# A change to a kernel

A Trainium2 kernel in raw Bass. Each change is traced through the code before it is run; then its result is given, and at the end why.

## The inputs

From the reference program:

~~~python
D_MODEL = 1024
BATCH = 1
SEQ = 512
DEPTH = 1
DEC_BATCH = 1
DEC_SEQ = 512
PAST_LEN = 128
MIX_WIDTH = D_MODEL
MLA_WIDTH = MIX_WIDTH // 2
POOL_WIDTH = MIX_WIDTH - MLA_WIDTH
N_HEADS = 8
QK_NOPE_DIM = 64
QK_ROPE_DIM = 32
QK_HEAD_DIM = QK_NOPE_DIM + QK_ROPE_DIM
V_HEAD_DIM = MLA_WIDTH // N_HEADS
Q_LORA_RANK = D_MODEL // 4
KV_LORA_RANK = D_MODEL // 8
ROPE_THETA = 10000.0
Q_BLOCK = 128
POOL_WINDOWS = (2, 4, 8, 16)
N_POOL_GROUPS = len(POOL_WINDOWS)
POOL_GROUP_DIM = POOL_WIDTH // N_POOL_GROUPS
IN_WIDTH = Q_LORA_RANK + KV_LORA_RANK + QK_ROPE_DIM + POOL_WIDTH
D_FF = 2816
CONV_WIDTH = 3
PLE_DIM = 256
EPS = 1e-6
kernel_name = 'hybrid_mla_pool_encoder'
_drawn_inputs = setup_inputs
def setup_inputs(seed: int = 0) -> dict:
    key = jax.random.key(seed)
    ks = jax.random.split(key, 24)
    f32 = jnp.float32
    def nrm(k, shape, fan_in):
        return jax.random.normal(k, shape, f32) * (fan_in ** -0.5)
    def gain(k, shape):
        return 1.0 + 0.05 * jax.random.normal(k, shape, f32)
    L = DEPTH
    return {
        'x_prompt': jax.random.normal(ks[0], (BATCH, SEQ, D_MODEL), f32),
        'x_sample': jax.random.normal(ks[1], (DEC_BATCH, DEC_SEQ, D_MODEL), f32),
        'p_prompt': jax.random.normal(ks[2], (DEPTH, BATCH, SEQ, PLE_DIM), f32),
        'p_sample': jax.random.normal(ks[3], (DEPTH, DEC_BATCH, DEC_SEQ, PLE_DIM), f32),
        'norm1': gain(ks[4], (L, D_MODEL)),
        'w_in': nrm(ks[5], (L, D_MODEL, IN_WIDTH), D_MODEL),
        'q_a_norm': gain(ks[6], (L, Q_LORA_RANK)),
        'w_q_b': nrm(ks[7], (L, Q_LORA_RANK, N_HEADS, QK_HEAD_DIM), Q_LORA_RANK),
        'kv_a_norm': gain(ks[8], (L, KV_LORA_RANK)),
        'w_kv_b': nrm(ks[9], (L, KV_LORA_RANK, N_HEADS, QK_NOPE_DIM + V_HEAD_DIM), KV_LORA_RANK),
        'pool_w': nrm(ks[10], (L, N_POOL_GROUPS, POOL_GROUP_DIM, POOL_GROUP_DIM), POOL_GROUP_DIM),
        'pool_scale': gain(ks[11], (L, POOL_WIDTH)),
        'w_out': nrm(ks[12], (L, MIX_WIDTH, D_MODEL), MIX_WIDTH),
        'norm2': gain(ks[13], (L, D_MODEL)),
        'w_up': nrm(ks[14], (L, D_MODEL, 2 * D_FF), D_MODEL),
        'conv_w': nrm(ks[15], (L, CONV_WIDTH, 2 * D_FF), CONV_WIDTH),
        'conv_b': 0.02 * jax.random.normal(ks[16], (L, 2 * D_FF), f32),
        'w_down': nrm(ks[17], (L, D_FF, D_MODEL), D_FF),
        'norm3': gain(ks[18], (L, D_MODEL)),
        'w_ple_gate': nrm(ks[19], (L, D_MODEL, D_MODEL), D_MODEL),
        'b_ple_gate': 0.02 * jax.random.normal(ks[20], (L, D_MODEL), f32),
        'w_ple_proj': nrm(ks[21], (L, PLE_DIM, D_MODEL), PLE_DIM),
        'final_norm': gain(ks[22], (D_MODEL,)),
    }
def setup_inputs(seed=0):
    import zlib
    import numpy as np
    out = dict(_drawn_inputs(seed))
    spreads = {}
    factors = {'q_a_norm': 8.0,
     'kv_a_norm': 8.0,
     'conv_b': 18.047,
     'norm3': 200.0,
     'b_ple_gate': 200.0,
     'pool_scale': 8.0,
     'norm2': 6.879,
     'p_prompt': 2.794,
     'p_sample': 2.796,
     'w_ple_gate': 3.976,
     'w_ple_proj': 2.785}
    for name, (base, spread) in spreads.items():
        noise = np.random.default_rng([zlib.crc32(name.encode()), seed]).standard_normal(out[name].shape)
        drawn = base * np.exp(spread * noise) if base else spread * noise
        out[name] = __import__('jax').numpy.asarray(drawn.astype(out[name].dtype))
    for name, factor in factors.items():
        out[name] = (out[name] * factor).astype(out[name].dtype)
    return out
~~~

## The kernel

This version passes the check below. Parts that the changes do not touch are left out, as marked.

~~~python
from contextlib import ExitStack
import numpy as np
import concourse.bass as bass
from concourse import mybir
F32 = mybir.dt.float32
F32R = mybir.dt.float32r
ACT = mybir.ActivationFunctionType
ALU = mybir.AluOpType
AX_X = mybir.AxisListType.X
P = 128
D = 1024
S = 512
NSEQ = 2
KT = D // P
TT = S // P
Q_RANK, KV_RANK, ROPE, NOPE, V_DIM, HEADS = 256, 128, 32, 64, 64, 8
HEAD = NOPE + ROPE
POOL_WINDOWS = (2, 4, 8, 16)
PAD = 8
UB = S + 2 * PAD
FF = 2816
FT = FF // P
NPAIR = FT // 2
EPS = 1e-6
LINE = 16
N1 = 4 * 2 * FT
N2, N3, GQ = N1 + KT, N1 + 2 * KT, N1 + 3 * KT
GKV, PSC, BG = GQ + 2, GQ + 3, GQ + 7
NPAR = BG + KT
T_IN, T_POOL, T_ATT, T_OUT = 0, 6, 9, 17
POOL_TILE = {3: 2, 2: 3, 1: 4, 0: 7}
MIX_BANK = (6, 7, 4, 5, 6, 7, 6, 7)
T_UP = T_OUT + NSEQ * KT
T_DN = T_UP
NU = 7 * NPAIR
T_GATE = T_DN + NU
DN_G = (0, None, 2, None, None, 1, None)
DN_S = (None, 1, None, 2, 0, None, 3)
DN_W = ((0, 0), None, (1, 0), None, None, None, (1, 1))
DN_T = (None, 3, None, 1, 0, 2, None)
DN_FRESH = (0, 1, 4)
DN_ADD = ((1, 4), (1, 0), (0, 4), (0, 4), (0, 0), (1, 4))
X3 = tuple((s, b + m) for s, b in ((1, 0), (0, 4), (0, 0), (1, 4)) for m in range(4))
X3_AT = {v: j for j, v in enumerate(X3)}
# ... lines 45 to 50 stand in the diff
UP_SLOT = {"1": 0, "6": 1, "5": 2, "2": 3, "7": 0, "3": 1, "4": 2}
UP_COUNT = {"2": 1, "1": 2, "6": 3, "5": 4, "7": 5, "3": 6, "4": 7}
ENTRY = ("1", "5", "6", "2", "7", "3", "4")
PIECE = {"1": 0, "2": 4, "b": 8, "3": 12, "5": 16, "6": 20, "7": 24, "4": 28}
WHOLE_DONE = (1, 2, 4, 8)
def encoder(nc, x, p_in, w, y, consts):
    with ExitStack() as ctx:
        def sb(name, shape, dt=F32):
            return ctx.enter_context(nc.sbuf_tensor(name, shape, dt))
        def sem(name):
            return ctx.enter_context(nc.semaphore(name))
        par = sb("par", [P, LINE * -(-NPAR // LINE)])
        XT = sb("XT", [P, NSEQ * KT * S])
        XH = sb("XH", [P, NSEQ, KT, S], F32R)
        XL = sb("XL", [P, NSEQ, KT, S], F32R)
        XS = (1, 0)
        xt = XT[:, :].rearrange("p (s k t) -> p s k t", s=NSEQ, k=KT)
        R = sb("R", [P, NSEQ, S])
        ident = sb("ident", [P, P])
        ones = sb("ones", [P, P])
        WR = sb("WR", [P, 2, KT, P])
        WH = sb("WH", [P, 2, KT, P], F32R)
        WL = sb("WL", [P, 2, KT, P], F32R)
        diag = sb("diag", [P, TT, P])
        edge = sb("edge", [P, 4, 2 * PAD])
        V_COL, R_COL, SSX, NB, FS, FV, FR, HALF, CP = 0, 40, 80, 88, 100, 116, 124, 132, 140
        RS, RC = FS, FV
        col = sb("col", [P, LINE * -(-(CP + 32) // LINE)])
        SF = sb("SF", [P, LINE * -(-5124 // LINE)])
        with ExitStack() as tail:
            TL = tail.enter_context(nc.sbuf_tensor("TL", [P, 14 * D], F32))
        GHL = sb("GHL", [P, 2, 2, NSEQ, S], F32R)
        WDHL = sb("WDHL", [P, 2, 2, D], F32R)
        CHL = sb("CHL", [P, 2, 3, NSEQ, S], F32R)
        RB = sb("RB", [P, S])
        xtok = [v.rearrange("p (a d) -> p a d", a=TT) for v in (SF[:, 0:TT * D], TL[:, 0:TT * D])]
        prow = XT[:, 4096 - 512:4096].rearrange("p (a d) -> p a d", a=4)
        SQ = SF[:, 0:1024].rearrange("p (s t) -> p s t", s=NSEQ)
        SQT = SF[:, 1024:1536]
        ub = SF[:, 1540:1540 + 2 * UB].rearrange("p (s t) -> p s t", s=NSEQ)
# ... lines 91 to 93 left out
        PD = XT[:, 0:4096].rearrange("p (s g t) -> p s g t", s=NSEQ, g=4)
        cs = XT[:, 4096:7168].rearrange("p (c s t) -> p c s t", c=3, s=NSEQ)
# ... lines 96 to 98 left out
        QF = R
# ... lines 100 to 108 left out
        SG = SF[:, 0:2048].rearrange("p (f s t) -> p f s t", f=2, s=NSEQ)
        CV = SF[:, 2048:3072].rearrange("p (s t) -> p s t", s=NSEQ)
# ... lines 111 to 115 left out
        def s1_buf(f):
            return (RB[:, :], R[:, 1, :])[f].rearrange("p (k m) -> p k m", k=4)
        S2 = R[:, 0, :].rearrange("p (k m) -> p k m", k=4)
# ... lines 119 to 143 left out
        ptok = TL[:, 8 * D:10 * D].rearrange("p (s t d) -> p s t d", s=NSEQ, t=TT)
# ... lines 145 to 149 left out
        PH, PL = (CHL[:, :, :, :, :].rearrange("p a c s t -> p (a c s t)")[:, b * D:(b + 2) * D].rearrange("p (k s t) -> p k s t", k=2, s=NSEQ)
# ... lines 151 to 154 left out
        xt_dram = nc.dram_tensor("xt_scratch", (P, NSEQ * KT * S), F32, kind="Internal").ap()
# ... lines 156 to 162 left out
        x_in, wd_in, g_in = lane_in, lane_in[:4], lane_in[4:]
# ... lines 164 to 175 left out
        x_tr, x_hi, x_split, x_sq = sem("x_tr"), sem("x_hi"), sem("x_split"), sem("x_sq")
# ... lines 177 to 182 left out
        chain, diff_ready = ([sem(f"{n}{s}") for s in range(NSEQ)] for n in ("window_steps", "diff_ready"))
# ... lines 184 to 214 left out
        def unit_done(n):
            p, k = divmod(n, NPAIR)
# ... lines 217 to 258 left out
        def windows(eng, g, s, steps, fused):
# ... lines 260 to 266 left out
            for k in range(g + 1):
                left, right = (1, 0) if k == 0 else (1 << (k - 1), 1 << (k - 1))
                lo, hi = lo + left, hi - right
                if g == 0:
                    done(eng.tensor_tensor(mean_u, u[:, PAD - 1:PAD + S - 1], u[:, PAD:PAD + S], ALU.add))
# ... lines 272 to 274 left out
                done(eng.tensor_tensor(nxt[:, lo:hi], cur[:, lo - left:hi - left], cur[:, lo + right:hi + right], ALU.add))
# ... lines 276 to 278 left out
            e0, e1 = (col[:, CP + 2 * PAD * s + PAD * e:CP + 2 * PAD * s + PAD * (e + 1)] for e in range(2))
            done(eng.tensor_tensor(e0, mid[:, 0:PAD], edge[:, g, 0:PAD], ALU.mult))
            done(eng.tensor_tensor(e1, mid[:, S - PAD:S], edge[:, g, PAD:2 * PAD], ALU.mult))
            eng.wait_ge(chain[s], steps)
            if fused:
                done(eng.scalar_tensor_tensor(mean_u, mid, 1.0 / POOL_WINDOWS[g], u[:, PAD:PAD + S],
                                              ALU.mult, ALU.subtract))
            else:
                done(eng.tensor_scalar(mean_u, mid, 1.0 / POOL_WINDOWS[g], 1.0, ALU.mult, ALU.mult))
                eng.wait_ge(chain[s], steps)
                done(eng.tensor_tensor(mean_u, mean_u, u[:, PAD:PAD + S], ALU.subtract))
            eng.wait_ge(chain[s], steps)
            eng.tensor_tensor(PD[:, s, g, 0:PAD], e0, u[:, PAD:2 * PAD], ALU.subtract)
            eng.tensor_tensor(PD[:, s, g, S - PAD:S], e1, u[:, S:S + PAD], ALU.subtract).then_inc(diff_ready[s], 1)
            eng.wait_ge(diff_ready[s], 4 - g)
            return steps
        def wtile(v):
            return v.rearrange("(k p) m -> p k m", p=P)
        @block.sync
        def _(sp):
            sp.dma_start(ident[:, :], consts["ident"]).then_inc(ident_in, 16)
            cols_in = [320, 256, 416 + 3 * P, 416 + 2 * P, 416 + P, 0, None, 128, 416]
            def load_x(s, q):
                cols = slice(q * 2 * P, (q + 1) * 2 * P)
                sp.dma_start(xtok[s][:, :, cols], x[s].rearrange("(t p) d -> p t d", p=P)[:, :, cols]).then_inc(x_in[s * TT + q], 16)
            def first_in(n):
                sp.dma_start(WR[:, n, :, :], wtile(w["w_in"][:, cols_in[n]:cols_in[n] + P])).then_inc(win_in[n], 16)
            load_x(0, 0)
            load_x(0, 1)
            first_in(0)
            load_x(0, 2)
            load_x(0, 3)
            load_x(1, 0)
            load_x(1, 1)
            first_in(1)
            load_x(1, 2)
            load_x(1, 3)
            def load_in(n):
# ... lines 317 to 323 stand in the diff
            sp.wait_ge(x_split, 2 * KT)
            load_in(3)
            for h in (1, 0):
                sp.dma_start(xt_dram[:, h * 4096:(h + 1) * 4096], XT[:, h * 4096:(h + 1) * 4096]).then_inc(xt_spilled[h], 16)
            for n in range(4, T_POOL):
                load_in(n)
            sp.wait_ge(w_lo, T_POOL - 1)
            sp.dma_start(WR[:, slot(T_POOL), 5:8, :], w["pool_w"][1:4].rearrange("g c d -> c g d")).then_inc(poolw_in, 16)
            for n in range(T_POOL + 1, T_ATT):
                load_in(n)
            sp.wait_ge(w_lo, T_ATT - 1)
            sp.dma_start(WR[:, slot(T_ATT), 4:5, :], w["pool_w"][0:1].rearrange("g c d -> c g d")).then_inc(poolw_in, 16)
            for k in range(2):
                sp.dma_start(WR[:, slot(T_ATT), 2 * k:2 * k + 2, 0:HEAD], w["w_q_b"][k * P:(k + 1) * P, 0:2, :]).then_inc(wq_in, 16)
            sp.dma_start(WR[:, slot(T_ATT), 5:7, :], w["w_kv_b"][:, 0:2, :]).then_inc(wkv_in, 16)
            with sp.Fori(1, HEADS // 2) as i:
                sp.wait_ge(w_lo, i * 2 + (T_ATT - 1))
                for k in range(2):
                    sp.dma_start(WR[:, slot(T_ATT), 2 * k:2 * k + 2, 0:HEAD],
                                 w["w_q_b"][k * P:(k + 1) * P, bass.ds(i * 2, 2), :]).then_inc(wq_in, 16)
                sp.wait_ge(w_lo, i * 2 + T_ATT)
                sp.dma_start(WR[:, slot(T_ATT + 1), 0:2, :], w["w_kv_b"][:, bass.ds(i * 2, 2), :]).then_inc(wkv_in, 16)
            def load_out(n):
                m = (n - T_OUT) % KT
                sp.wait_ge(w_lo, n - 1)
                sp.dma_start(WR[:, slot(n), :, :], wtile(w["w_out"][:, m * P:(m + 1) * P])).then_inc(ring_in[slot(n)], 16)
            def load_raw(i, f, r):
                cols = bass.ds(i * 2 * P + (f * P + (r // 2) * FF), P)
                sp.dma_start(quarter(f, r), w["w_up"][4 * P * (r % 2):4 * P * (r % 2 + 1), cols].rearrange("(k p) m -> p k m", p=P)).then_inc(raw_in[f][r % 2], 16)
            def load_first(r):
                sp.dma_start(RAWE[:, r // 2, 4 * (r % 2):4 * (r % 2) + 4, :], w["w_up"][4 * P * (r % 2):4 * P * (r % 2 + 1), (r // 2) * FF:(r // 2) * FF + P].rearrange(
                    "(k p) m -> p k m", p=P)).then_inc(raw_in[0][r % 2], 16)
            def store_x2(piece, s, a, b):
                cols = slice((XS[s] * KT + a) * S, (XS[s] * KT + b) * S)
# ... lines 358 to 446 left out
            def load_down(n):
                p, k = divmod(n, NPAIR)
# ... lines 449 to 456 left out
            def load_g(n):
                p, k = divmod(n, NPAIR)
# ... lines 459 to 511 left out
            for k in range(NSEQ * KT):
# ... lines 513 to 517 left out
                if k == NSEQ * KT - 3:
                    store(0)
            store(1)
            for a in range(3):
                sp.wait_ge(out_done[a], 16 * ((NSEQ * TT + 2 - a) // 3))
        @block.tensor
        def _(pe):
            def x_unit(u):
                s, f = divmod(u, KT)
                pe.wait_ge(x_in[s * TT + f // 2], 16)
                if u >= 5:
                    pe.wait_ge(x_split, u - 4)
                b = x_bank(u)
                for t in range(TT):
                    ins = pe.transpose(b[:, t * P:(t + 1) * P], xtok[s][:, t, f * P:(f + 1) * P], ident[:, :])
                ins.then_inc(x_tr, 1)
            def in_tile(a, s, kts=range(KT), fresh=False):
                n = a + (a >= T_POOL)
                for k in kts:
                    if fresh:
                        pe.wait_ge(x_split, s * KT + k + 1)
                    ins = mm3(pe, ps[2 * (a % 2) + s][:, :], WH[:, slot(n), k, :], WL[:, slot(n), k, :],
                              XH[:, s, k, :], XL[:, s, k, :], k == 0, k == KT - 1)
                    if k == KT - 1:
                        ins.then_inc(acc_ready, 1)
# ... lines 543 to 570 left out
            pe.wait_ge(par_copied, 1)
            pe.transpose(ps[7][:, 0:88], prow[0:88, 0, :], ident[0:88, 0:88])
            pe.transpose(ps[7][:, 88:176], prow[0:88, 1, :], ident[0:88, 0:88])
            pe.wait_ge(gains_in, 16 * 6)
            rest = NPAR - N2
            pe.transpose(ps[7][:, 256:256 + rest], prow[0:rest, 2, :], ident[0:rest, 0:rest]).then_inc(par_tr, 1)
            pe.wait_ge(w_lo, 1)
            for k in range(KT):
                in_tile(0, 0, [k], fresh=True)
                x_unit(5 + k)
            for k in range(KT):
                in_tile(0, 1, [k], fresh=True)
                if k < 3:
                    x_unit(KT + 5 + k)
            for a in range(1, 8):
                if a == 6:
                    for q in range(4):
                        mix(q)
                pe.wait_ge(w_lo, a + (a >= T_POOL) + 1)
                for s in range(NSEQ):
                    if a >= 2:
                        pe.wait_ge(acc_free, 2 * (a - 2) + s + 1)
                    if a == 7:
                        if s == 0:
                            in_tile(a, s, range(4))
                            pe.wait_ge(sq_ready, 4)
                            pe.wait_ge(v_ready, 3)
                            sums(6, 1).then_inc(ss_ready, 1)
                            in_tile(a, s, range(4, KT))
                            pe.wait_ge(mix_hi, 3)
                            spread(B_Q, 4)
                        else:
                            in_tile(a, s, range(6))
                            pe.wait_ge(mix_hi, 4)
# ... lines 605 to 613 stand in the diff
                        spread(B_KV + 1, 5)
                    if a == 6 and s == 0:
                        mix(4)
                        mix(5)
                if a == 2:
                    pe.wait_ge(sq_ready, 2)
                    for s in range(NSEQ):
                        ins = sums(6, s)
                    ins.then_inc(ss_ready, 1)
                if a == 3:
                    pe.wait_ge(r_copied, 2)
                    spread(B_KV, 4)
                if a == 6:
                    pe.wait_ge(mix_hi, 5)
                    pe.wait_ge(sq_ready, 3)
                    sums(6, 0).then_inc(ss_ready, 1)
            def project_q(i, j, free, count):
                s, h = divmod(j, 2)
                if j == 0:
                    pe.wait_ge(w_lo, i * 2 + (T_ATT + 1))
                pe.wait_ge(free, count)
                for k in range(2):
                    ins = mm3(pe, ps[0][:, :], WH[:, slot(T_ATT), 2 * k + h, :], WL[:, slot(T_ATT), 2 * k + h, :],
                              CHL[:, 0, k, s, :], CHL[:, 1, k, s, :], k == 0, k == 1)
                ins.then_inc(q_proj, 1)
            def project_k(i, s, free, count):
                if s == 0:
                    pe.wait_ge(w_lo, i * 2 + (T_ATT + 2))
                pe.wait_ge(free, count)
                bank = 0 if i else (1, 6)[s]
                a, b = kv_place(i)
                ins = mm3(pe, ps[bank][:, :], WH[:, a, b, :], WL[:, a, b, :],
                          CHL[:, 0, 2, s, :], CHL[:, 1, 2, s, :], True, True)
                ins.then_inc(k_proj, 1)
# ... lines 648 to 663 left out
            def scores(i, u):
                j, t = divmod(u, TT)
                s, h = divmod(j, 2)
# ... lines 667 to 820 left out
            def whole(c, ks=range(KT)):
                s, val = divmod(c, 2)
# ... lines 823 to 842 left out
                for kind in STEADY:
                    pe.wait_ge(uw_lo, i * 14 + (base + UP_COUNT[kind]))
                    if kind == "1":
                        pe.wait_ge(conv_done, i * 8 + (before + 1))
                    if kind == "6":
                        pe.wait_ge(conv_done, i * 8 + (before + 4))
                    if kind == "5":
                        pe.wait_ge(conv_done, i * 8 + (before + 3))
                    if kind == "2":
                        pe.wait_ge(m_copied, copy_at(0, i, f, True))
                    if kind == "7":
                        pe.wait_ge(m_summed, sum_at(1, i, f, True))
                    if kind == "4":
                        pe.wait_ge(m_summed, sum_at(2, i, f, True))
                    product(kind, f, UP_SLOT[kind])
            def down(n):
                p, k = divmod(n, NPAIR)
                pe.wait_ge(w_lo, T_DN + n + 1)
                pe.wait_ge(g_lo, n + 1)
                wh, wl = up_w(WH, d_slot(n)), up_w(WL, d_slot(n))
                for m in range(4):
                    if k == 0:
                        if p < 2:
                            pe.wait_ge(conv_done, 4 * FT - 4 * (1 - p))
                        elif p == 2:
                            pe.wait_ge(m_copied, 4 * NPAIR + m + 1)
                        else:
                            pe.wait_ge(dn_free, 4 * (p - 3) + m + 1)
                    ins = mm3(pe, ps[4 * (p % 2) + m][:, :], wh[:, m, :], wl[:, m, :], GH[:, n % 4, :], GL[:, n % 4, :],
                              k == 0 and p in DN_FRESH, k == NPAIR - 1, skip=True)
                    if k == NPAIR - 1:
                        ins.then_inc(dn_ready, 1)
                if k < NPAIR - 1:
                    ins.then_inc(dn_tile, 1)
            whole(0, range(0, 2))
            pe.wait_ge(sq_sum, 2 * KT - 1)
            pe.wait_ge(x_sq, 2 * TT + 1)
            for t in range(TT):
                pe.matmul(ps[6][:, TT + t:TT + t + 1], SQ[:, 1, t * P:(t + 1) * P], ones[:, 0:1], start=True, stop=False)
                ins = pe.matmul(ps[6][:, TT + t:TT + t + 1], SQT[:, t * P:(t + 1) * P], ones[:, 0:1], start=False, stop=True)
            ins.then_inc(ss_ready, 1)
            whole(0, range(2, KT))
            spread(B_X2 + 1, 5)
            whole(1)
            entry("1")
            whole(2)
            whole(3)
            for kind in ENTRY[1:]:
                entry(kind)
            with pe.Fori(1, NPAIR) as i:
                up(i, 0)
                up(i, 1)
            for n in range(NU - 2):
                down(n)
            pe.wait_ge(sq_sum, 15 + 12)
            sums(6, 0).then_inc(ss_ready, 1)
            for n in range(NU - 2, NU):
                down(n)
            spread(B_X3, 7)
            def gate(k):
                s, m = divmod(k, KT)
                n, c = T_GATE + k, k % 2
                pe.wait_ge(w_lo, n + 1)
                if k >= 2:
                    pe.wait_ge(gz_ready, k - 1)
                else:
                    pe.wait_ge(dn_free, 16 + c + 1)
                for a in range(KT):
                    if m == 0:
                        pe.wait_ge(b_lo, 32 + X3_AT[s, a] + 1)
                    ins = mm3(pe, ps[4 + c][:, :], WH[:, slot(n), a, :], WL[:, slot(n), a, :],
                              XH[:, s, a, :], XL[:, s, a, :], a == 0, a == KT - 1)
                ins.then_inc(gate_ready, 1)
# ... lines 916 to 937 left out
            pe.wait_ge(v_ready, 7)
            pe.wait_ge(sq_sum, 15 + 2 * KT)
            pe.wait_ge(dn_free, 24)
            sums(2, 1).then_inc(ss_ready, 1)
            gate(KT)
            pe.wait_ge(r_copied, 3)
            spread(B_X3 + 1, 3)
            gate(KT + 1)
            pe.wait_ge(r_copied, 4)
            pe.wait_ge(x4_ready, KT)
            turn_x4(0, [0, 1])
            gate(KT + 2)
            gate(KT + 3)
            turn_x4(0, [2, 3])
            for k in range(KT + 4, 2 * KT):
                gate(k)
            pe.wait_ge(x4_ready, 2 * KT)
            turn_x4(1)
        @block.scalar
        def _(act):
            act.dma_start(prow[0:KT, 3, :], w["norm1"].rearrange("(k p) -> k p", p=P)).then_inc(norm1_in, 16)
            small = [("norm2", 8), ("norm3", 8), ("q_a_norm", 2), ("kv_a_norm", 1), ("pool_scale", 4),
                     ("b_ple_gate", 8)]
            r = 0
            for name, k in small:
                act.dma_start(prow[r:r + k, 2, :], w[name].rearrange("(k p) -> k p", p=P)).then_inc(gains_in, 16)
                r += k
            taps = [w["conv_w"][k] for k in range(3)] + [w["conv_b"]]
            for k in range(4):
                h = (k % 2) * 44
                act.dma_start(prow[h:h + 44, k // 2, :], taps[k].rearrange("(k p) -> k p", p=P)).then_inc(taps_in, 16)
            def x_unit(u):
                s, f = divmod(u, KT)
                act.wait_ge(x_tr, u + 1)
# ... lines 972 to 982 stand in the diff
            act.activation(SF[:, 4096:4097], ones[:, 0:1], ACT.Copy)
            act.wait_ge(par_copied, 1)
            for u in range(3):
                x_unit(u)
            act.wait_ge(win_in[0], 16)
            act.wait_ge(rot_done, 2)
            split_w_hi(act, 0, None, 0)
            for u in range(3, 2 * KT):
# ... lines 991 to 998 stand in the diff
            def c_split(c, s):
                act.activation(CHL[:, 0, c, s, :], cs[:, c, s, :], ACT.Copy).then_inc(c_hi, 1)
            def diff_hi(q):
                g, s = 3 - q // 2, q % 2
                act.wait_ge(diff_ready[s], 4 - g)
                if q == 6:
                    act.wait_ge(acc_ready, 16)
                act.activation(diff_pair(q)[0], PD[:, s, g, :], ACT.Copy).then_inc(d_hi, 1)
            def mix_out(q):
                g, s = 3 - q // 2, q % 2
                act.wait_ge(mix_ready, q + 1)
                act.activation(PD[:, s, g, :] if g else XH[:, s, 4, :], ps[MIX_BANK[q]][:, :], ACT.Copy,
                               scale=par[:, PSC + g:PSC + g + 1]).then_inc(mix_hi, 1)
            def keep(q):
                g, s = 3 - q // 2, q % 2
                act.wait_ge(mix_hi, q + 1)
                act.activation(XH[:, s, 4 + g, :], PD[:, s, g, :], ACT.Copy).then_inc(keep_hi, 1)
            def load_hi(n, free, count):
                act.wait_ge(win_in[slot(n)], 16 * (n // 2 + 1 - (n > T_POOL and n % 2 == 0)))
                split_w_hi(act, n, free, count)
            load_hi(2, acc_ready, 2)
            copy_r(B_X, 4)
            copy_r(B_X + 1, 5)
            for s in range(NSEQ):
                act.wait_ge(kr_ready, s + 1)
                for h in range(2):
                    act.activation(KH[NOPE:HEAD, s, h, :], SQ[NOPE:HEAD, s, :], ACT.Copy).then_inc(kr_hi, 1)
            load_hi(3, acc_ready, 4)
            load_hi(4, acc_ready, 6)
            load_hi(5, acc_ready, 8)
            diff_hi(0)
            diff_hi(1)
            act.wait_ge(poolw_in, 16)
            split_w_hi(act, T_POOL, acc_ready, 10, base=5)
# ... lines 1033 to 1037 left out
            for s in range(NSEQ):
# ... lines 1039 to 1048 left out
            for s in range(NSEQ):
# ... lines 1050 to 1062 left out
            def q_split(i, j):
                s, h = divmod(j, 2)
# ... lines 1065 to 1074 left out
            def exponent(i, u):
# ... lines 1076 to 1078 left out
                act.activation(p_buf(i * 16 + u), s_bank(i * 16 + u)[:, :], ACT.Exp,
                               bias=col[:, NB + u % 4:NB + u % 4 + 1],
                               accum_out=col[:, RS + u:RS + u + 1]).then_inc(exp_done, 1)
            def turned(i, u):
                j, t = divmod(u, TT)
# ... lines 1084 to 1221 left out
            act.activation(SQT, xt[:, XS[1], KT - 1, :], ACT.Square).then_inc(x_sq, 1)
# ... lines 1223 to 1233 left out
            def taps_of(q, val, f):
                return col[:, CP + 2 * (2 * q + val) + f:CP + 2 * (2 * q + val) + f + 1]
# ... lines 1236 to 1378 left out
            for n in range(4, NU):
                down_w(n)
                down_g(n)
                p, k = divmod(n, NPAIR)
# ... lines 1383 to 1409 left out
            def finish(tiles):
                for t in tiles:
                    for h in range(2):
# ... lines 1413 to 1416 left out
                        act.activation(SQ[:, h, :], f_bank(g)[:, :], ACT.Square,
                                       accum_out=col[:, FS + g:FS + g + 1]).then_inc(f_sq, 1)
# ... lines 1419 to 1436 left out
        def _(dve):
# ... lines 1438 to 1440 left out
            dve.memset(col[:, HALF:HALF + 8], -0.5).then_inc(consts_set, 1)
            dve.wait_ge(par_tr, 1)
            dve.tensor_copy(par[:, N1:N2], ps[7][:, 0:KT]).then_inc(par_copied, 1)
            dve.wait_ge(par_copied, 1)
            def x_turned(u):
                s, f = divmod(u, KT)
                dve.wait_ge(x_hi, u + 1)
                dve.tensor_copy(xt[:, XS[s], f, :], x_bank(u)[:, :])
            def x_low(u):
                s, f = divmod(u, KT)
                dve.wait_ge(x_hi, u + 1)
                dve.scalar_tensor_tensor(XL[:, s, f, :], x_bank(u)[:, :], par[:, N1 + f:N1 + f + 1],
                                         f32(XH[:, s, f, :]), ALU.mult, ALU.subtract).then_inc(x_split, 1)
            for u in range(3):
                if u not in ACT_TURNED:
                    x_turned(u)
                x_low(u)
            split_w_lo(dve, 0, 0)
            for u in range(3, KT):
                if u not in ACT_TURNED:
                    x_turned(u)
                x_low(u)
            dve.wait_ge(par_tr, 2)
            dve.tensor_copy(par[:, 0:N1], ps[7][:, 0:N1])
            dve.tensor_copy(par[:, N2:NPAR], ps[7][:, 256:256 + NPAR - N2]).then_inc(par_copied, 1)
            for u in range(KT, 2 * KT):
                if u not in ACT_TURNED:
                    x_turned(u)
                x_low(u)
            split_w_lo(dve, 1, 1)
            def mean(out, total, n, done=None):
                dve.tensor_scalar(out, total, 1.0 / n, EPS, ALU.mult, ALU.add).then_inc(done, 1)
            def diagonal(q, cols):
                dve.wait_ge(col_ready, cols)
                if q:
                    dve.wait_ge(rb_ready, q)
# ... lines 1477 to 1483 stand in the diff
            diagonal(B_X + 1, 1)
            for s in range(NSEQ):
                dve.memset(ub[:, s, 0:PAD], 0.0)
                ins = dve.memset(ub[:, s, PAD + S:UB], 0.0)
            ins.then_inc(pads_zero, 1)
            dve.wait_ge(tabs_in, 32)
            def times_r(n, s, out):
                dve.wait_ge(r_copied, s + 1)
                dve.wait_ge(acc_ready, 2 * n + s + 1)
                return dve.tensor_tensor(out, ps[2 * (n % 2) + s][:, :], R[:, s, :], ALU.mult).then_inc(acc_free, 1)
            def mix_low(q):
                s = q % 2
                dve.wait_ge(mix_hi, q + 1)
                dve.scalar_tensor_tensor(XL[:, s, 4, :], ps[MIX_BANK[q]][:, :], par[:, PSC:PSC + 1],
                                         f32(XH[:, s, 4, :]), ALU.mult, ALU.subtract).then_inc(mix_lo, 1)
            def latent(a, c, s):
                times_r(a, s, cs[:, c, s, :])
                dve.wait_ge(acc_free, 2 * a + s + 1)
            def pooled(a, s, done):
                if done:
                    dve.wait_ge(diff_ready[s], done)
                times_r(a, s, ub[:, s, PAD:PAD + S])
            def apply(c, s, gain, bank):
                dve.scalar_tensor_tensor(cs[:, c, s, :], cs[:, c, s, :], par[:, gain:gain + 1], ps[bank][:, :],
                                         ALU.mult, ALU.mult).then_inc(c_applied, 1)
            def latent_low(c, s, count):
                dve.wait_ge(c_hi, count)
                dve.tensor_tensor(CHL[:, 1, c, s, :], cs[:, c, s, :], f32(CHL[:, 0, c, s, :]), ALU.subtract).then_inc(c_lo, 1)
            chained = 0
            for n in range(1):
                if n == 0:
                    for s in range(NSEQ):
                        kr = (w1, w2)[s][:, 0:S]
                        times_r(n, s, kr)
# ... lines 1518 to 1520 left out
                        dve.tensor_tensor(SQT[NOPE:HEAD, :], kr[HEAD:P, :], tab_k[HEAD:P, :], ALU.mult).then_inc(kr_step, 1)
                        dve.tensor_tensor(SQ[NOPE:HEAD, s, :], kr[NOPE:HEAD, :], tab_k[NOPE:HEAD, :], ALU.mult).then_inc(kr_step, 1)
                        dve.wait_ge(kr_step, 2 * s + 2)
                        dve.tensor_tensor(SQ[NOPE:HEAD, s, :], SQ[NOPE:HEAD, s, :], SQT[NOPE:HEAD, :], ALU.add).then_inc(kr_ready, 1)
                    for s in range(NSEQ):
# ... lines 1526 to 1530 left out
            for s in range(NSEQ):
# ... lines 1532 to 1541 left out
            mean(col[:, V_COL + 8:V_COL + 16], ps[6][:, 0:8], KV_RANK, v_ready)
# ... lines 1543 to 1552 left out
            for s in range(NSEQ):
# ... lines 1554 to 1558 left out
            for s in range(NSEQ):
# ... lines 1560 to 1566 left out
            mean(col[:, V_COL + 16:V_COL + 20], ps[6][:, 0:4], Q_RANK, v_ready)
            diagonal(B_Q, 3)
            dve.wait_ge(ss_ready, 3)
            mean(col[:, V_COL + 20:V_COL + 24], ps[6][:, 4:8], Q_RANK, v_ready)
# ... lines 1571 to 1582 left out
            def rotate(i, j):
# ... lines 1584 to 1589 left out
                dve.tensor_tensor(QF[0:HEAD, j % 2, :], ps[0][0:HEAD, :], tab_q[0:HEAD, :], ALU.mult).then_inc(q_step, 1)
                if n:
                    dve.wait_ge(q_rot, n)
                dve.tensor_tensor(QTMP[NOPE:HEAD, :], ps[0][HEAD:P, :], tab_q[HEAD:P, :], ALU.mult).then_inc(qf_ready, 1)
            def add_turned(j):
                dve.wait_ge(q_step, j + 1)
                dve.wait_ge(qf_ready, j + 1)
                dve.tensor_tensor(QF[NOPE:HEAD, j % 2, :], QF[NOPE:HEAD, j % 2, :], QTMP[NOPE:HEAD, :],
                                  ALU.add).then_inc(q_rot, 1)
# ... lines 1599 to 1604 left out
            def q_low(i, j):
                s, h = divmod(j, 2)
# ... lines 1607 to 1609 left out
            def maximum(i, u):
                dve.wait_ge(s_ready, i * 16 + u + 1)
                dve.tensor_reduce(col[:, NB + u % 4:NB + u % 4 + 1], s_bank(i * 16 + u)[:, :], AX_X, ALU.max,
                                  negate=True).then_inc(max_ready, 1)
            def inverse(i, s):
# ... lines 1615 to 1617 left out
                dve.reciprocal(col[:, RC + 8 * s:RC + 8 * s + 8], col[:, RS + 8 * s:RS + 8 * s + 8]).then_inc(rc_ready, 1)
            def scale_rows(i, s):
                dve.wait_ge(o_ready, i * 2 + s + 1)
                dve.wait_ge(rr_copied, i * 2 + s + 1)
                dve.tensor_tensor(RB[:, :], ps[6][:, :], RB[:, :], ALU.mult).then_inc(o_norm, 1)
# ... lines 1623 to 1714 left out
            def add_out(s, m):
                dve.wait_ge(wo_ready, s * KT + m + 1)
                dve.tensor_tensor(xt[:, XS[s], m, :], xt[:, XS[s], m, :], ps[m % 4][:, :], ALU.add).then_inc(x2_ready, 1)
            def norm_x2(s, m):
# ... lines 1719 to 1721 left out
                dve.scalar_tensor_tensor(xt[:, XS[s], m, :], xt[:, XS[s], m, :], par[:, N2 + m:N2 + m + 1], ps[4 + s][:, :],
                                         ALU.mult, ALU.mult).then_inc(t_ready, 1)
# ... lines 1724 to 1730 left out
            def norm2(s):
                dve.wait_ge(ss_ready, 4 + s)
                mean(col[:, V_COL + 24 + 4 * s:V_COL + 28 + 4 * s], ps[6][:, 4 * s:4 * s + 4], D, v_ready)
# ... lines 1734 to 1793 left out
            def add_u2(i, f, steady=True):
                dve.wait_ge(m_done, done_at("6", i, f, steady))
                dve.wait_ge(m_copied, copy_at(0, i, f, steady))
                dve.tensor_tensor(ps[4 * f + 1][:, :], ps[4 * f + 1][:, :], E1[:, f, :], ALU.add).then_inc(m_summed, 1 if steady else 2)
            def add_v(i, f, steady=True):
                dve.wait_ge(m_copied, copy_at(1, i, f, steady))
                dve.wait_ge(m_summed, sum_at(0, i, f, steady))
                dve.tensor_tensor(ps[4 * f + 2][:, :], ps[4 * f + 1][:, :], M5C[:, f, :], ALU.add).then_inc(m_summed, 1 if steady else 2)
            def add_c22(i, f, steady=True):
# ... lines 1803 to 1805 left out
                dve.tensor_tensor(ps[4 * f + 3][:, :], ps[4 * f + 1][:, :], M5C[:, f, :], ALU.add).then_inc(m_summed, 1 if steady else 2)
            def taps_of(q, val, f):
                return col[:, CP + 2 * (2 * q + val) + f:CP + 2 * (2 * q + val) + f + 1]
            def tap_left(i, f, c):
# ... lines 1810 to 1812 left out
                dve.scalar_tensor_tensor(out[:, 1:S], ps[4 * f + bank][:, 0:S - 1], taps_of(0, val, f), out[:, 1:S],
                                         ALU.mult, ALU.add).then_inc(tap0, 1)
            def tap_right(i, f, c):
# ... lines 1816 to 1818 left out
                dve.scalar_tensor_tensor(out[:, 0:S - 1], ps[4 * f + bank][:, 1:S], taps_of(2, val, f), out[:, 0:S - 1],
                                         ALU.mult, ALU.add).then_inc(conv_done, 1)
            def product(i, f, s):
                dve.wait_ge(silu_done, i * 4 + (2 * f + s + 1))
                dve.wait_ge(conv_done, i * 8 + (4 * f + (4, 2)[s]))
                dve.tensor_tensor(SG[:, f, s, :], SG[:, f, s, :], CV[:, s, :], ALU.mult).then_inc(g_ready, 1)
# ... lines 1825 to 1928 left out
            def sum_u2(m):
                dve.wait_ge(dn_ready, 4 + m + 1)
                dve.wait_ge(m_copied, 4 * NPAIR + m + 1)
                dve.tensor_tensor(ps[4 + m][:, :], ps[4 + m][:, :], M1C[:, m, :], ALU.add).then_inc(m_summed, 1)
            def add_down(j):
                g, m = divmod(j, 4)
# ... lines 1935 to 1943 left out
                dve.tensor_tensor(xt[:, XS[s], base + m, :], xt[:, XS[s], base + m, :], ps[4 * (1 - g % 2) + m][:, :],
                                  ALU.add).then_inc(dn_free, 1)
            def x3_low(j):
                s, m = X3[j]
                dve.wait_ge(b_hi, 32 + j + 1)
                dve.scalar_tensor_tensor(XL[:, s, m, :], xt[:, XS[s], m, :], par[:, N3 + m:N3 + m + 1], f32(XH[:, s, m, :]),
                                         ALU.mult, ALU.subtract).then_inc(b_lo, 1)
# ... lines 1951 to 1954 left out
            for n in range(4, NU):
                down_wl(n)
                down_gl(n)
                p, k = divmod(n, NPAIR)
# ... lines 1959 to 1976 left out
            def gate(k):
                s, m = divmod(k, KT)
# ... lines 1979 to 1982 left out
                dve.tensor_tensor(GZ[:, c, :], ps[4 + c][:, :], R[:, s, :], ALU.mult).then_inc(gz_ready, 1)
# ... lines 1984 to 1987 left out
                dve.tensor_tensor(GS[c], ps[c][:, :], GS[c], ALU.mult).then_inc(gp_ready, 1)
                dve.wait_ge(gp_ready, k + 1)
                dve.tensor_tensor(xt[:, XS[s], m, :], xt[:, XS[s], m, :], GS[c], ALU.add).then_inc(x4_ready, 1)
                if k + 2 < 2 * KT:
                    ple_low(k + 2)
            def finish(tiles):
                def stats(t):
                    dve.wait_ge(f_sq, 2 * t + 2)
                    dve.tensor_tensor(col[:, FV + t:FV + t + 1], col[:, FS + 2 * t:FS + 2 * t + 1],
                                      col[:, FS + 2 * t + 1:FS + 2 * t + 2], ALU.add).then_inc(f_sum, 1)
                    dve.wait_ge(f_sum, t + 1)
                    mean(col[:, FV + t:FV + t + 1], col[:, FV + t:FV + t + 1], D, f_v)
                stats(tiles[0])
                for t in tiles:
# ... lines 2002 to 2006 left out
                    for h in range(2):
                        cols = slice(h * S, (h + 1) * S)
                        dve.scalar_tensor_tensor(OT[:, t % 3, cols], f_bank(2 * t + h)[:, :],
                                                 col[:, FR + t:FR + t + 1], gain_row[:, cols], ALU.mult, ALU.mult).then_inc(f_out, 1)
            def norm3(s):
                dve.wait_ge(ss_ready, 6 + s)
                mean(col[:, V_COL + 32 + 4 * s:V_COL + 36 + 4 * s], ps[2 if s else 6][:, 4 * s:4 * s + 4], D, v_ready)
# ... lines 2014 to 2038 left out
        def _(pool):
            def rot_columns(n, k):
                q = ROPE // 2
                pool.tensor_scalar(WR[:, slot(n), 0:k, HEAD:HEAD + q], WR[:, slot(n), 0:k, HEAD - q:HEAD], -1.0, 1.0,
                                   ALU.mult, ALU.mult).then_inc(rot_done, 1)
                pool.tensor_copy(WR[:, slot(n), 0:k, HEAD + q:P], WR[:, slot(n), 0:k, NOPE:NOPE + q]).then_inc(rot_done, 1)
            def root(q, n, count):
                pool.wait_ge(v_ready, count)
                pool.tensor_tensor(col[:, R_COL + 4 * q:R_COL + 4 * q + n], col[:, V_COL + 4 * q:V_COL + 4 * q + n],
                                   col[:, HALF:HALF + n], ALU.pow).then_inc(col_ready, 1)
# ... lines 2049 to 2053 left out
            for s in range(NSEQ):
                pool.wait_ge(acc_free, 2 + s + 1)
                pool.tensor_tensor(SQ[:, s, :], cs[:, 2, s, :], cs[:, 2, s, :], ALU.mult).then_inc(sq_ready, 1)
# ... lines 2057 to 2065 left out
            def add_turned(n):
                pool.wait_ge(q_step, n + 1)
                pool.wait_ge(qf_ready, n + 1)
                pool.tensor_tensor(QF[NOPE:HEAD, n % 2, :], QF[NOPE:HEAD, n % 2, :], QTMP[NOPE:HEAD, :],
                                   ALU.add).then_inc(q_rot, 1)
# ... lines 2071 to 2079 left out
            for s in range(NSEQ):
                pool.wait_ge(acc_free, 10 + s + 1)
                pool.tensor_tensor(SQ[:, s, :], cs[:, 0, s, :], cs[:, 0, s, :], ALU.mult).then_inc(sq_part, 1)
            pool.wait_ge(wq_in, 32)
            rot_columns(T_ATT, 4)
            for s in range(NSEQ):
# ... lines 2086 to 2088 left out
                pool.tensor_tensor(SQT, cs[:, 1, s, :], cs[:, 1, s, :], ALU.mult).then_inc(sq_part, 1)
                pool.wait_ge(sq_part, s + 3)
                pool.tensor_tensor(SQ[:, s, :], SQ[:, s, :], SQT, ALU.add).then_inc(sq_ready, 1)
# ... lines 2092 to 2105 left out
            def row_diagonals(i, s):
# ... lines 2107 to 2109 left out
                for h in range(2):
                    for t in range(TT):
                        c = RC + 8 * s + 4 * h + t
                        ins = pool.tensor_scalar(DR[h][:, t * P:(t + 1) * P], ident[:, :], col[:, c:c + 1], 1.0,
                                                 ALU.mult, ALU.mult)
# ... lines 2115 to 2137 left out
            def squares(s, m, ready, count, done):
                pool.wait_ge(ready, count)
                pool.tensor_tensor(SQT, xt[:, XS[s], bass.ds(m, 1), :], xt[:, XS[s], bass.ds(m, 1), :], ALU.mult).then_inc(sq_mul, 1)
                pool.wait_ge(sq_mul, done)
                pool.tensor_tensor(SQ[:, s, :], SQ[:, s, :], SQT, ALU.add).then_inc(sq_sum, 1)
                pool.wait_ge(sq_sum, done)
# ... lines 2144 to 2146 left out
            def place_taps(i, first=False):
                if not first:
                    pool.wait_ge(conv_done, i * 8)
                pool.tensor_copy(col[:, CP:CP + 16].rearrange("p (k f) -> p k f", f=2),
# ... lines 2151 to 2154 left out
            with pool.Fori(0, KT) as m:
                squares(0, m, x2_ready, m + 1, m + 1)
# ... lines 2157 to 2160 left out
            combine(s1_buf(1), quarter(1, 2), quarter(1, 3), ALU.add, 2, step=2)
# ... lines 2162 to 2164 left out
            with pool.Fori(0, KT - 1) as m:
                squares(1, m, x2_ready, m + (KT + 1), m + (KT + 1))
# ... lines 2167 to 2172 left out
            def up_sums(i, f):
# ... lines 2174 to 2177 left out
                combine(s1_buf(f), quarter(f, 2), quarter(f, 3), ALU.add, n + (base + 1))
# ... lines 2179 to 2194 left out
            def s_pair(i):
                pool.wait_ge(g_ready, i * 4 + 4)
                sum_s(SB[:, 0, :], SG[:, 0, 0, :], SG[:, 1, 0, :], ALU.add, i * 4 + 2)
# ... lines 2198 to 2229 left out
            for j in range(NSEQ * KT):
                s = X3[j][0]
                pool.wait_ge(x3_sq, j + 1)
                pool.tensor_tensor(SQ[:, s, :], SQ[:, s, :], sq3[j % 2], ALU.add).then_inc(sq_sum, 1)
# ... lines 2234 to 2237 left out
            for t in range(NSEQ * TT):
                pool.wait_ge(f_v, t + 1)
                pool.tensor_tensor(col[:, FR + t:FR + t + 1], col[:, FV + t:FV + t + 1], col[:, HALF:HALF + 1],
# ... lines 2241 to 2255 left out
def kernel(**inputs):
# ... lines 2257 to 2268 left out
    y = [nc.dram_tensor(f"out_{i}", (S, D), F32, kind="ExternalOutput").ap() for i in range(NSEQ)]
    encoder(nc, x, p_in, w, y, consts)
    r = _run(nc, [arrays], core_ids=[0])
    return tuple(r.results[0][f"out_{i}"].reshape(1, S, D) for i in range(NSEQ))
~~~

## The check

Each version is built for the chip and then run in the instruction-level simulator with its race detector on. The run must end, and the outputs must be finite and agree with the reference within bounds. A version can fail by a data race, a semaphore race, a deadlock, NaN or inf, wrong values, a read of memory that it has not written, or a refusal by the build. The simulator fills memory that was never written with NaN and refuses most reads of bytes that still belong to an earlier tile.

## Change 1, to the kernel above

~~~diff
--- before.py
+++ after.py
@@ -45,6 +45,7 @@
 X3_ADDED = tuple(b + m for b in (5, 13, 17, 21) for m in range(4))
 B_X, B_KV, B_Q, B_X2, B_X3 = 0, 2, 4, 6, 8
 ACT_TURNED = (1, 3, 5, 7, 9)
+ACT_SQUARES = 5
 BANK = {"1": 0, "2": 0, "6": 1, "7": 1, "4": 1, "5": 2, "3": 2}
 FRESH = ("1", "6", "5")
 STEADY = ("1", "6", "5", "2", "7", "3", "4")
@@ -317,7 +318,7 @@
                 sp.wait_ge(w_lo, n - 1)
                 sp.dma_start(WR[:, slot(n), :, :], wtile(w["w_in"][:, cols_in[n]:cols_in[n] + P])).then_inc(win_in[slot(n)], 16)
             load_in(2)
-            sp.wait_ge(x_sq, 2 * TT)
+            sp.wait_ge(x_sq, ACT_SQUARES)
             sp.dma_start(tab_q, consts["rope_q"]).then_inc(tabs_in, 16)
             sp.dma_start(tab_k, consts["rope_k"]).then_inc(tabs_in, 16)
             sp.dma_start(edge[:, :, :], consts["pool_edge"].partition_broadcast(P)).then_inc(edge_in, 16)
@@ -605,9 +606,9 @@
                             spread(B_Q + 1, 5)
                             in_tile(a, s, range(6, KT))
                     elif (a, s) in ((1, 1), (2, 0)):
-                        in_tile(a, s, range(6 if s else 2))
+                        in_tile(a, s, range(3 if s else 2))
                         spread(B_X + 1 - s, 5 - s)
-                        in_tile(a, s, range(6 if s else 2, KT))
+                        in_tile(a, s, range(3 if s else 2, KT))
                     else:
                         in_tile(a, s)
                     if a == 4 and s == 1:
@@ -972,11 +973,12 @@
                 if u in ACT_TURNED:
                     act.activation(xt[:, XS[s], f, :], x_bank(u)[:, :], ACT.Copy)
                 act.activation(XH[:, s, f, :], x_bank(u)[:, :], ACT.Copy, scale=par[:, N1 + f:N1 + f + 1]).then_inc(x_hi, 1)
-            def squares(s):
-                for t in range(TT):
+            def squares(rows):
+                for row in rows:
+                    s, t = divmod(row, TT)
                     act.wait_ge(x_in[s * TT + t], 16)
-                    if s + t:
-                        act.wait_ge(x_sq, s * TT + t)
+                    if row:
+                        act.wait_ge(x_sq, row)
                     act.activation(SF[:, 4096:5120], xtok[s][:, t, :], ACT.Square,
                                    accum_out=col[:, SSX + s * TT + t:SSX + s * TT + t + 1]).then_inc(x_sq, 1)
             act.wait_ge(consts_set, 1)
@@ -991,8 +993,7 @@
                 x_unit(u)
             act.wait_ge(win_in[1], 16)
             split_w_hi(act, 1, None, 0)
-            squares(0)
-            squares(1)
+            squares(range(ACT_SQUARES))
             def copy_r(q, bank):
                 act.wait_ge(rb_ready, q + 1)
                 act.activation(R[:, q % 2, :], ps[bank][:, :], ACT.Copy).then_inc(r_copied, 1)
@@ -1477,7 +1478,15 @@
                 for t in range(TT):
                     ins = dve.tensor_scalar(diag[:, t, :], ident[:, :], col[:, R_COL + 4 * q + t:R_COL + 4 * q + t + 1], None, ALU.mult)
                 ins.then_inc(diag_ready, 1)
-            dve.wait_ge(x_sq, 2 * TT)
+            for row in range(ACT_SQUARES, NSEQ * TT):
+                s, t = divmod(row, TT)
+                dve.wait_ge(x_in[row], 16)
+                if row > ACT_SQUARES:
+                    dve.wait_ge(x_split, NSEQ * KT + row - ACT_SQUARES)
+                dve.tensor_tensor_reduce(R[:, :, :].rearrange("p s t -> p (s t)"), xtok[s][:, t, :], xtok[s][:, t, :], 1.0, 0.0,
+                                         ALU.mult, ALU.add, col[:, SSX + row:SSX + row + 1]).then_inc(x_split, 1)
+            dve.wait_ge(x_split, NSEQ * KT + NSEQ * TT - ACT_SQUARES)
+            dve.wait_ge(x_sq, ACT_SQUARES)
             mean(col[:, V_COL:V_COL + 8], col[:, SSX:SSX + 8], D, v_ready)
             split_w_lo(dve, 2, 2)
             diagonal(B_X, 1)
~~~

### Trace

1. The diff, hunk by hunk.
 - New constant `ACT_SQUARES = 5`.
 - SP: the wait before the `tab_q`, `tab_k` and `edge` loads drops from x_sq 8 to x_sq 5.
 - PE: for (a, s) = (1, 1) the k loop splits at 3 instead of 6, around `spread(B_X, 4)`. For (2, 0) it stays at 2.
 - ACT: `squares` takes a list of rows (scratch SF[4096:5120], sums in col SSX+row, semaphore x_sq).
 - ACT: the two calls for rows 0..7 become one call for rows 0..4.
 - DVE: rows 5, 6, 7 are new `tensor_tensor_reduce` instructions that read xtok[1], write R and col SSX+5..7 and increment x_split. The waits before `mean` become x_split 19 and x_sq 5.

2. The ACT rows. `s, t = divmod(row, TT)` gives (0,0), (0,1), (0,2), (0,3), (1,0). Row 0 has no x_sq wait; row 1 waits for 1 and row 4 for 4. Each waits for the one before it, so the shared scratch SF[4096:5120] is written in order. After row 4, x_sq is 5.

3. The DVE rows. Row 5: s=1, t=1, x_in[5] at 16. Row 6 waits for x_split 16+6-5 = 17, row 7 for 18, and the last wait is 16+8-5 = 19. `x_low` supplies 16 increments for u=0..15 and the rows supply three more, so 19 is reached. All these printed increments come from DVE, whose queue is strict FIFO by the Trainium skill (TensorE page). The waits of SP for 16 and of PE for at most 16 keep their meaning, since the extra increments come after them.

4. Operands of the new instruction. Both inputs are the same [128, 1024] view of TL starting at partition 0, so they start in one quadrant. R is [128, 2, 512] F32, viewed as [128, 1024], which matches D. The sum lands in a [P,1] column of F32 col. All are SBUF.
 Does each row load everything that it reads? x_in[5] alone covers only columns 256..511 of sequence 1, because `load_x` fills column blocks for all t. DVE has passed `x_low(15)`, which waits for x_hi 16. ACT gave that after x_tr 16, and PE made transposes f=0..7 of s=1 after waiting for x_in[4..7]. Hence all columns have landed before row 5.

5. Could R be touched by someone else? ACT `copy_r` writes R[:, 0, :] after rb_ready 1. That needs PE's spread, hence the diagonal, hence col_ready, hence `root` on Pool after v_ready from `mean`. `mean` follows the x_split 19 wait. The chain closes the write-after-write on R.

6. Does `mean(col[:, V_COL:V_COL + 8], col[:, SSX:SSX + 8], ...)` see all eight sums? Columns 0..4 are covered by x_sq 5 and columns 5..7 by x_split 19. The explicit wait also meets the Trainium skill's warning (VectorE page) that the DRAIN does not make a same-engine read-after-write safe.
 The following memsets of ub at SF[1540..2596] overlap xtok[0]. ACT reads that in rows 0..3, done by x_sq 5; the transposes are done by x_hi 16.

7. The SP wait. If `tab_q` and `tab_k` lie in the scratch SF[4096:5120], x_sq 5 is enough, since DVE uses R as scratch. If they lay in TL[0:4096], they would meet the DVE reads of rows 5..7. Their definitions are in left-out lines, so this place stays undecided and is not counted. `edge` is its own buffer.

8. The PE split. At (1, 1) `range(3)` then `spread(B_X, 4)` then `range(3, KT)` still covers k=0..7 once, with start at k=0 and stop at k=7. The spread uses bank 4, while the tile uses bank 2*1+1 = 3. The diagonal for B_X needs v_ready and `split_w_lo(dve, 2, 2)`, whose high half needs acc_ready 2; both increments come from a=0, before a=1. No cycle arises here. `diagonal(B_X + 1, 1)` needs rb_ready 1, which PE gives at (1, 1), before it waits for acc_free 1 at (2, 0).

9. Which other waits count x_sq? Its increments fell from eight to five in this phase, so every later threshold matters. The printed lines after the attention hold one more increment on ACT:
 `act.activation(SQT, xt[:, XS[1], KT - 1, :], ACT.Square).then_inc(x_sq, 1)`
 and one more wait on PE, between `whole(0, range(0, 2))` and the sum of squares for x2:
 `pe.wait_ge(x_sq, 2 * TT + 1)`
 With TT = 4 that wait is for 9. Before the change the count was 8 (rows 0..7) + 1 = 9, exactly met. Neither line is in the diff.

10. Counting after the change: rows 0..4 give 5, and the SQT square gives 1, total 6. DVE's three rows increment x_split, not x_sq. Could a left-out line supply the missing three? The old threshold `2 * TT + 1` matches the printed increments exactly, and the diff adds none in any left-out line. So x_sq stops at 6 and PE waits for 9 for ever.

11. What hangs behind it. PE's FIFO is held before `ins.then_inc(ss_ready, 1)` for x2 of sequence 1. `norm2(1)` on DVE waits for `ss_ready, 4 + s` = 5, so it never gets the mean. `whole(0, range(2, KT))`, all up and down products and the gates follow on PE and never issue. SP's final out_done waits cannot be met. The stall does not depend on timing.

12. Weighing. The new DVE rows, their scratch in R and the first-norm statistics all come out ordered. The placement of the tables cannot be settled from the printed lines and is only a possible earlier race. The wait for x_sq 9 against a total of 6 is certain on every schedule, so the run is forecast to stop with PE blocked before the x2 statistics of sequence 1.

Verdict before the run: it deadlocks (chance of passing: 3 in 100).

### Result

The version deadlocked.

~~~text
DeadlockException: Deadlock detected!
simulate(): machine quiescent with 56 timeline(s) still parked — deadlock:
  core 0 I-190: parked on SemWait { wait: SyncWait { sync_type: semaphore, id: 223, ant_name: Some("uw_lo"), wait_mode: sem_ge_imm, wait_value: Some(12), wait_reg: None }, receive_overhead_ns: 0 }
  core 0 I-2846: parked on SemWait { wait: SyncWait { sync_type: semaphore, id: 150, ant_name: Some("x_sq"), wait_mode: sem_ge_imm, wait_value: Some(9), wait_reg: None }, receive_overhead_ns: 29 }
  core 0 I-5820: parked on SemWait { wait: SyncWait { sync_type: semaphore, id: 212, ant_name: Some("t_ready"), wait_mode: sem_ge_imm, wait_value: Some(9), wait_reg: None }, receive_overhead_ns: 8 }
[cut]
~~~

## Trying a fix

Steps 9 and 10 found it: I-2846 is parked on x_sq for 9, the PE line `pe.wait_ge(x_sq, 2 * TT + 1)`, while ACT supplies only 5 + 1 = 6. The threshold must count `ACT_SQUARES` rows plus the later SQT square.

~~~diff
--- before.py
+++ after.py
@@ -878,5 +878,5 @@
             whole(0, range(0, 2))
             pe.wait_ge(sq_sum, 2 * KT - 1)
-            pe.wait_ge(x_sq, 2 * TT + 1)
+            pe.wait_ge(x_sq, ACT_SQUARES + 1)
             for t in range(TT):
                 pe.matmul(ps[6][:, TT + t:TT + t + 1], SQ[:, 1, t * P:(t + 1) * P], ones[:, 0:1], start=True, stop=False)
~~~

The sixth increment is the SQT square itself, so the new threshold is reachable and still guards the PE read of SQT. ACT orders it after row 4, and the earlier SP and DVE waits for 5 stay valid. The remaining risk is a left-out wait that still counts eight rows, or a table placement fault. The first run reached the x2 phase with only the deadlock reported, which makes an earlier race unlikely. Chance of passing: 87 in 100.

The patched version passed the check.

The pass confirms that a total of 6 meets PE's wait and that no second fault lay behind it in the simulator; the patched version was not run on a chip. The patch cures the fault: the sixth increment is the `SQT` square, so PE still reads it only once written. It gives up nothing of the change and adds no order. No other printed wait on `x_sq` keeps the old count.

## Why change 1 failed

The rule comes from the code and the message: a semaphore wait needs a total that its increments reach. Before the change, eight row increments and the `SQT` square met PE's wait exactly. A chip would hang too, since the debugging page of the Trainium skill names unsatisfiable semaphore waits as a cause of hangs; a chip was not run.

The trace in hindsight. Steps 9 and 10 decided it, and they hold. Recounts agree: `x_split` reaches 16 + 3 = 19, `ub` ends at 1540 + 2 × 528 = 2596, (1, 1) uses bank 3, and `norm2(1)` waits for `ss_ready` 5.

Step 7 left open whether the tables overlap what DVE reads, because their definitions are left out. The patched version keeps that early `x_sq` wait and the three DVE rows, so the race detector's pass closes the doubt for the simulator only. Steps 5 and 8 lean on the left-out body of `spread` for `rb_ready`, and step 10 on no left-out line raising `x_sq`, which the message and the pass support. The trace named no second fault, and the pass showed none.

To carry over. When increments of a semaphore are removed or moved to another semaphore, recount every wait on the old one, including waits far from the diff whose thresholds are written with the old count.
